# Scratch-buffer placement, PE warm-up and modulation pacing across the hybrid mixer and the start of attention

A Trainium2 kernel in Tile, reviewed for correctness before it was run.

## The reference

~~~python
import math
import jax, jax.numpy as jnp
from jax import lax
import numpy as np
D_MODEL = 1024
BATCH = 1
SEQ = 512
DEPTH = 2
EPS = 1e-6
D_FF = -(-8 * D_MODEL // (3 * 256)) * 256
POOL_WINDOWS = (2, 4, 8, 16)
POOL_WIDTH = D_MODEL // 2
POOL_GROUP = POOL_WIDTH // len(POOL_WINDOWS)
HGRN_HEADS = 4
HGRN_DK = 128
HGRN_DV = (D_MODEL // 2) // HGRN_HEADS
HGRN_CHUNK = 64
HGRN_KW = HGRN_HEADS * HGRN_DK
HGRN_VW = HGRN_HEADS * HGRN_DV
HYB_IN = POOL_WIDTH + 2 * HGRN_KW + 2 * HGRN_VW
HYB_OUT = POOL_WIDTH + HGRN_VW
DIL_GROUPS = ((128, 1), (512, 4), (2048, 16))
ATT_HEADS_PER_GROUP = 8
ATT_HEAD_DIM = 64
ATT_GROUP_WIDTH = ATT_HEADS_PER_GROUP * ATT_HEAD_DIM
N_ATT_HEADS = len(DIL_GROUPS) * ATT_HEADS_PER_GROUP
ATT_QKV = 3 * len(DIL_GROUPS) * ATT_GROUP_WIDTH
ATT_OUT = ATT_GROUP_WIDTH
REL_BUCKETS = 32
REL_MAX_DIST = 2048
N_HYB = (DEPTH + 1) // 2
N_ATT = DEPTH // 2
kernel_name = 'hybrid_pool_hgrn2_dilated_attn_trunk'
def rms_norm(x, gain):
    xf = x.astype(jnp.float32)
    y = xf * lax.rsqrt(jnp.mean(xf * xf, axis=-1, keepdims=True) + EPS)
    return (y * gain.astype(jnp.float32)).astype(x.dtype)
def t5_bucket(dist):
    max_exact = REL_BUCKETS // 2
    df = jnp.maximum(dist, 1).astype(jnp.float32)
    large = max_exact + (jnp.log(df / max_exact) / math.log(REL_MAX_DIST / max_exact)
                         * (REL_BUCKETS - max_exact)).astype(jnp.int32)
    large = jnp.minimum(large, REL_BUCKETS - 1)
    return jnp.where(dist < max_exact, dist, large)
def pool_mixer(u, w, scale):
    B, S, _ = u.shape
    uf = u.astype(jnp.float32)
    wmax = max(POOL_WINDOWS)
    cs = jnp.cumsum(uf, axis=1)
    cs_pad = jnp.pad(cs, ((0, 0), (wmax, 0), (0, 0)))
    pos = jnp.arange(S)
    diffs = []
    for gi, win in enumerate(POOL_WINDOWS):
        sl = slice(gi * POOL_GROUP, (gi + 1) * POOL_GROUP)
        window_sum = cs[:, :, sl] - cs_pad[:, wmax - win: wmax - win + S, sl]
        count = jnp.minimum(pos + 1, win).astype(jnp.float32)[None, :, None]
        diffs.append(window_sum / count - uf[:, :, sl])
    d = jnp.stack(diffs, axis=2)
    y = jnp.einsum('bsgc,gcd->bsgd', d, w.astype(jnp.float32)).reshape(B, S, POOL_WIDTH)
    return (y * scale.astype(jnp.float32)).astype(u.dtype)
def hgrn2_mixer(q_raw, f_raw, v_raw, g_raw, lb, out_gain):
    B, S, _ = q_raw.shape
    H, K, V, C = HGRN_HEADS, HGRN_DK, HGRN_DV, HGRN_CHUNK
    n = S // C
    q = jax.nn.silu(q_raw.astype(jnp.float32)).reshape(B, S, H, K)
    z = f_raw.astype(jnp.float32).reshape(B, S, H, K)
    lb = lb.astype(jnp.float32).reshape(H, K)
    log_f = jnp.logaddexp(jnp.log(lb), jnp.log1p(-lb) + jax.nn.log_sigmoid(z))
    k = (1.0 - lb) * jax.nn.sigmoid(-z)
    v = v_raw.astype(jnp.float32).reshape(B, S, H, V)
    def chunks(t):
        return t.reshape(B, n, C, H, t.shape[-1]).transpose(1, 0, 3, 2, 4)
    qc, kc, vc, lfc = chunks(q), chunks(k), chunks(v), chunks(log_f)
    bc = jnp.cumsum(lfc, axis=3)
    causal = jnp.tril(jnp.ones((C, C), dtype=bool))
    def step(state, inp):
        qt, kt, vt, bt = inp
        b_last = bt[:, :, -1:, :]
        o_inter = jnp.einsum('bhtk,bhkv->bhtv', qt * jnp.exp(bt), state)
        rel = jnp.where(causal[:, :, None], bt[:, :, :, None, :] - bt[:, :, None, :, :], -jnp.inf)
        a = jnp.einsum('bhtsk,bhsk->bhts', qt[:, :, :, None, :] * jnp.exp(rel), kt)
        o_intra = jnp.einsum('bhts,bhsv->bhtv', a, vt)
        k_dec = kt * jnp.exp(b_last - bt)
        state = (jnp.exp(b_last[:, :, 0, :, None]) * state
                 + jnp.einsum('bhsk,bhsv->bhkv', k_dec, vt))
        return state, o_inter + o_intra
    state0 = jnp.zeros((B, H, K, V), jnp.float32)
    _, o = lax.scan(step, state0, (qc, kc, vc, bc))
    o = o.transpose(1, 0, 3, 2, 4).reshape(B, S, H, V)
    o = rms_norm(o, out_gain) * jax.nn.silu(g_raw.astype(jnp.float32).reshape(B, S, H, V))
    return o.reshape(B, S, HGRN_VW).astype(q_raw.dtype)
def _to_strided(t, dil, blk):
    B, S, H, E = t.shape
    L = S // dil
    nb = -(-L // blk)
    t = t.reshape(B, L, dil, H, E).transpose(0, 2, 1, 3, 4)
    t = jnp.pad(t, ((0, 0), (0, 0), (0, nb * blk - L), (0, 0), (0, 0)))
    return t.reshape(B, dil, nb, blk, H, E)
def _from_strided(t, S):
    B, dil, nb, blk = t.shape[:4]
    tail = t.shape[4:]
    L = S // dil
    t = t.reshape(B, dil, nb * blk, *tail)[:, :, :L]
    return jnp.moveaxis(t, 1, 2).reshape(B, S, *tail)
def dilated_group_attention(q, k, v, win, dil, bias_table):
    S = q.shape[1]
    blk = win // dil
    qs = _to_strided(q * ATT_HEAD_DIM ** -0.5, dil, blk)
    ks = _to_strided(k, dil, blk)
    vs = _to_strided(v, dil, blk)
    nb = qs.shape[2]
    def with_prev(t):
        prev = jnp.pad(t[:, :, :-1], ((0, 0), (0, 0), (1, 0), (0, 0), (0, 0), (0, 0)))
        return jnp.concatenate([prev, t], axis=3)
    kk, vv = with_prev(ks), with_prev(vs)
    qi = jnp.arange(blk)[:, None]
    ki = jnp.arange(2 * blk)[None, :]
    dist = blk + qi - ki
    band = (dist >= 0) & (dist <= blk)
    bias = bias_table[t5_bucket(jnp.maximum(dist, 0) * dil)].astype(jnp.float32).transpose(2, 0, 1)
    has_prev = (jnp.arange(nb) > 0)[:, None, None] | (ki >= blk)[None]
    mask = band[None] & has_prev
    s = jnp.einsum('brnqhe,brnkhe->brnhqk', qs, kk) + bias
    s = jnp.where(mask[None, None, :, None], s, -jnp.inf)
    m = jnp.max(s, axis=-1, keepdims=True)
    p = jnp.exp(s - m)
    l = jnp.sum(p, axis=-1, keepdims=True)
    mt = jnp.moveaxis(m, 3, 4)
    lt = jnp.moveaxis(l, 3, 4)
    o = jnp.einsum('brnhqk,brnkhe->brnqhe', p, vv) / lt
    return _from_strided(o, S), _from_strided(mt, S), _from_strided(lt, S)
def dilated_attention_mixer(qkv, rel_bias):
    B, S, _ = qkv.shape
    G, Hg = len(DIL_GROUPS), ATT_HEADS_PER_GROUP
    t = qkv.astype(jnp.float32).reshape(B, S, 3, G, Hg, ATT_HEAD_DIM)
    outs, maxes, dens = [], [], []
    for gi, (win, dil) in enumerate(DIL_GROUPS):
        o, m, l = dilated_group_attention(t[:, :, 0, gi], t[:, :, 1, gi], t[:, :, 2, gi], win, dil,
                                          rel_bias[:, gi * Hg:(gi + 1) * Hg])
        outs.append(o)
        maxes.append(m)
        dens.append(l)
    o_all = jnp.stack(outs)
    m_all = jnp.stack(maxes)
    l_all = jnp.stack(dens)
    w = l_all * jnp.exp(m_all - jnp.max(m_all, axis=0, keepdims=True))
    o = jnp.sum(w * o_all, axis=0) / jnp.sum(w, axis=0)
    return o.reshape(B, S, ATT_OUT).astype(qkv.dtype)
def swiglu(h, w_in, w_out):
    a, b = jnp.split(h @ w_in, 2, axis=-1)
    return (jax.nn.silu(a) * b) @ w_out
def modulation(c, w, b):
    return jnp.split(jax.nn.silu(c) @ w + b, 3, axis=-1)
def sandwich(x, mod, g_pre, g_post, fn):
    shift, scale, gate = mod
    h = rms_norm(x, g_pre) * (1.0 + scale[:, None]) + shift[:, None]
    return x + gate[:, None] * rms_norm(fn(h), g_post)
def setup_inputs(seed: int = 0) -> dict:
    key = jax.random.key(seed)
    ks = jax.random.split(key, 17)
    def nrm(k, shape, scale):
        return jax.random.normal(k, shape, jnp.float32) * scale
    D = D_MODEL
    return {
        'x': nrm(ks[0], (BATCH, SEQ, D), 1.0),
        'c': nrm(ks[1], (BATCH, D), 1.0),
        'ada_w': nrm(ks[2], (DEPTH, 2, D, 3 * D), D ** -0.5),
        'ada_b': nrm(ks[3], (DEPTH, 2, 3 * D), 0.01),
        'norm_pre': 1.0 + nrm(ks[4], (DEPTH, 2, D), 0.1),
        'norm_post': 1.0 + nrm(ks[5], (DEPTH, 2, D), 0.1),
        'ffn_w_in': nrm(ks[6], (DEPTH, D, 2 * D_FF), D ** -0.5),
        'ffn_w_out': nrm(ks[7], (DEPTH, D_FF, D), D_FF ** -0.5),
        'hyb_w_in': nrm(ks[8], (N_HYB, D, HYB_IN), D ** -0.5),
        'hyb_w_out': nrm(ks[9], (N_HYB, HYB_OUT, D), HYB_OUT ** -0.5),
        'pool_w': nrm(ks[10], (N_HYB, len(POOL_WINDOWS), POOL_GROUP, POOL_GROUP), POOL_GROUP ** -0.5),
        'pool_scale': 1.0 + nrm(ks[11], (N_HYB, POOL_WIDTH), 0.1),
        'hgrn_lb_logits': nrm(ks[12], (N_HYB, HGRN_KW), 1.0),
        'hgrn_out_norm': 1.0 + nrm(ks[13], (N_HYB, HGRN_DV), 0.1),
        'att_w_qkv': nrm(ks[14], (N_ATT, D, ATT_QKV), D ** -0.5),
        'att_w_out': nrm(ks[15], (N_ATT, ATT_OUT, D), ATT_OUT ** -0.5),
        'rel_bias': nrm(ks[16], (REL_BUCKETS, N_ATT_HEADS), 0.5),
    }
def reference(x, c, ada_w, ada_b, norm_pre, norm_post, ffn_w_in, ffn_w_out, hyb_w_in, hyb_w_out,
              pool_w, pool_scale, hgrn_lb_logits, hgrn_out_norm, att_w_qkv, att_w_out, rel_bias):
    lb_cum = jnp.cumsum(jax.nn.softmax(hgrn_lb_logits.astype(jnp.float32), axis=0), axis=0)
    lower_bounds = jnp.maximum(lb_cum - lb_cum[:1], 0.0)
    split_at = [POOL_WIDTH, POOL_WIDTH + HGRN_KW, POOL_WIDTH + 2 * HGRN_KW, POOL_WIDTH + 2 * HGRN_KW + HGRN_VW]
    for layer in range(DEPTH):
        j = layer // 2
        if layer % 2 == 0:
            def mixer(h, j=j):
                u, qr, fr, vr, gr = jnp.split(h @ hyb_w_in[j], split_at, axis=-1)
                y = jnp.concatenate([pool_mixer(u, pool_w[j], pool_scale[j]),
                                     hgrn2_mixer(qr, fr, vr, gr, lower_bounds[j], hgrn_out_norm[j])], axis=-1)
                return y @ hyb_w_out[j]
        else:
            def mixer(h, j=j):
                return dilated_attention_mixer(h @ att_w_qkv[j], rel_bias) @ att_w_out[j]
        def ffn(h, l=layer):
            return swiglu(h, ffn_w_in[l], ffn_w_out[l])
        x = sandwich(x, modulation(c, ada_w[layer, 0], ada_b[layer, 0]), norm_pre[layer, 0], norm_post[layer, 0], mixer)
        x = sandwich(x, modulation(c, ada_w[layer, 1], ada_b[layer, 1]), norm_pre[layer, 1], norm_post[layer, 1], ffn)
    return x
_drawn_inputs = setup_inputs
def setup_inputs(seed=0):
    import zlib
    import numpy as np
    out = dict(_drawn_inputs(seed))
    spreads = {}
    factors = {}
    for name, (base, spread) in spreads.items():
        noise = np.random.default_rng([zlib.crc32(name.encode()), seed]).standard_normal(out[name].shape)
        drawn = base * np.exp(spread * noise) if base else spread * noise
        out[name] = __import__('jax').numpy.asarray(drawn.astype(out[name].dtype))
    for name, factor in factors.items():
        out[name] = (out[name] * factor).astype(out[name].dtype)
    return out
~~~

## The kernel before

This version passed the check below.

Parts that the change does not touch are left out, as marked.

~~~python
import math
from contextlib import ExitStack
import numpy as np
import concourse.bacc as bacc
import concourse.bass as bass
import concourse.tile as tile
from concourse import mybir
from concourse._compat import with_exitstack
from concourse.bass_utils import run_bass_kernel_spmd
F32 = mybir.dt.float32
F32R = mybir.dt.float32r
I32 = mybir.dt.int32
AF = mybir.ActivationFunctionType
ALU = mybir.AluOpType
P = 128
D = 1024
ND = D // P
T = 512
HT = T // 2
D_FF = 2816
NF = D_FF // P
EPS = 1e-6
HEADS = 4
WINDOWS = (2, 4, 8, 16)
PADW = 16
GROUPS = ((128, 1), (512, 4), (2048, 16))
BUCKETS = 32
MAX_DIST = 2048
MASKED = -1e30
KA = D + 1
LEVELS = (1, 2, 4, 8, 16)
W0 = 259
VEC0, VEC1 = 383, 255
UNIT = 512
F_UNITS = 24
T_UNITS = 8
R_UNITS = 14
O_UNITS = 4
O_OFF, H_OFF = 28, 8
SWING = (4, 4, 4, 4)
SWING2 = (4, 4, 4)
N_SWING2 = sum(SWING2)
AHEAD_OPS = 3
ENDS = ((8, ((29, ''), (40, ''), (85, ''), (107, ''), (121, ''), (131, 'p'), (131, '')), ((42, 'p'), (76, 'pd'), (116, 'd'), (143, ''), (166, ''), (177, 'p'), (197, 'd'))), (7, ((18, ''), (35, ''), (78, ''), (100, ''), (109, ''), (109, 'p'), (118, '')), ((35, ''), (41, 'pdd'), (78, ''), (119, ''), (124, ''), (124, ''), (124, 'd'))), (4, ((1, ''), (11, ''), (45, ''), (74, ''), (77, 'dp'), (77, 'p'), (77, '')), ((64, 'd'), (88, 'pd'), (88, 'd'), (155, ''), (169, ''), (171, ''), (175, ''))), (4, ((19, 'p'), (38, ''), (85, '')), ()))
WARM = 9, 5, 7
HEAD = 8
PRE = 1
LAST_WARM = 3, 5
ADA = 12, 16
EARLY = 7
class Arena:
    def __init__(self):
        self.clock = 0
        self.closed = {"h"}
        self.tiles, self.used, self.free_at = {}, {}, {}
    def add(self, name, tile, units):
        self.tiles[name] = tile
        self.used[name] = [False] * units
        self.free_at[name] = [0] * units
    def drop(self, name):
        assert not any(self.used[name]), name
        for d in (self.tiles, self.used, self.free_at):
            del d[name]
    def free_units(self, name=None):
        return sum(not u for n, t in self.used.items() for u in t if (n not in self.closed if name is None else name == n))
    def alloc(self, units, only=None):
        best = None
        for name, used in self.used.items():
            if name[0] not in only or (len(only) > 1 and name in self.closed) if only else name in self.closed:
                continue
            n = len(used)
            for s in range(0, n - units + 1, 1 if units == 1 else 2):
                if any(used[s : s + units]):
                    continue
                whole = units == 1 and name != "t" and not used[min(s ^ 1, n - 1)]
                key = (whole, max(self.free_at[name][s : s + units]), name, s)
                if best is None or key < best:
# ... lines 78 to 81 left out
        for i in range(s, s + units):
            self.used[name][i] = True
        return (name, s, units)
    def get(self, units, only=None):
        r = self.alloc(units, only)
        assert r is not None, (units, self.free_units(), {n: "".join(".x"[u] for u in v) for n, v in self.used.items()})
        return r
    def free(self, r):
# ... lines 90 to 136 left out
def level_masks():
# ... lines 138 to 142 left out
    m = np.tile(m, (1, 4, 8))
    return np.ascontiguousarray(m.transpose(1, 0, 2).reshape(P, -1))
@with_exitstack
def trunk(ctx: ExitStack, tc: tile.TileContext, a: dict, out: bass.AP, last: int = 3):
    nc = tc.nc
    pe, act, dve, pool, sp = nc.tensor, nc.scalar, nc.vector, nc.gpsimd, nc.sync
    sb = ctx.enter_context(tc.tile_pool(name="sb", bufs=1))
    adp = ctx.enter_context(tc.tile_pool(name="ad", bufs=3))
    psp = ctx.enter_context(tc.tile_pool(name="ps", bufs=1, space=bass.MemoryType.PSUM))
    drp = ctx.enter_context(tc.tile_pool(name="dr", bufs=1, space=bass.MemoryType.DRAM))
    ar, rr, tr = Arena(), Arena(), Arena()
    tr.add("t", sb.tile([P, T_UNITS * UNIT], F32, tag="t", name="t"), T_UNITS)
    ar.add("f", sb.tile([P, F_UNITS * UNIT], F32, tag="f", name="f"), F_UNITS)
    rr.add("r", sb.tile([P, R_UNITS * UNIT], F32R, tag="r", name="r"), R_UNITS)
    rr.add("o", sb.tile([P, O_UNITS * UNIT + 48], F32R, tag="o", name="o")[:, O_OFF : O_OFF + O_UNITS * UNIT], O_UNITS)
    ctx.enter_context(tc.tile_pool(name="far", bufs=1, side="right")).tile([P, 24], F32, tag="pad", name="pad")
    swings = [{"pool": None, "of": None, "units": u, "name": z, "side": side} for z, u, side in (("s", SWING, "left"), ("z", SWING2, "right"))]
    n_swing = [0]
    def swing_to(*arenas):
# ... lines 162 to 168 left out
        for z, arena in change:
# ... lines 170 to 172 left out
            z["of"], z["pool"] = arena, tc.tile_pool(name=f"swing{n_swing[0]}", bufs=1, side=z["side"], reuse_waits="tile")
            p = z["pool"].__enter__()
            for i, u in enumerate(z["units"]):
                name = f"{z['name']}{i}"
                t = p.tile([P, u * UNIT], F32 if arena is ar else F32R, tag=name, name=f"swing{n_swing[0]}_{i}")
                arena.add(name, t, u)
    bk = Banks([psp.tile([P, 512], F32, tag=f"bank{i}", name=f"bank{i}") for i in range(8)])
    cst = sb.tile([P, 512], F32, tag="cst", name="cst")
# ... lines 181 to 209 left out
    SYNC = mybir.DependencyInfo(mybir.DependencyClass.Sync, mybir.DependencyReason.DATA)
    NOSYNC = mybir.DependencyInfo(mybir.DependencyClass.NoSync, mybir.DependencyReason.DATA)
    def mm(bank, o, lhsT, rhs, start, stop):
# ... lines 213 to 217 left out
        else:
            tc.add_manual_dep(ins, first_of[bank], NOSYNC, reason="the bank's flags")
        return i
    def after(d, lag=3):
        if len(marks) >= lag:
            tc.add_manual_dep(d.ins, marks[-lag], NOSYNC, reason="no sooner than it is of use")
# ... lines 224 to 316 left out
    sil = sb.tile([P, KA], F32, tag="sil", name="sil")
    def ada_load(i):
        if i in ada["loaded"] or i < ada["next"] or i >= 96:
            return
        t = adp.tile([P, KA], F32, tag="ada", name="ada_w")
        d = sp.dma_start(t, a["ada"][i])
        if i >= 16:
            after(d)
        ada["loaded"][i] = t
    def ada_half(k):
# ... lines 327 to 332 left out
        ada["next"] = i + 1
        return dve.scalar_tensor_tensor(w, w, 1.0, sil, ALU.mult, ALU.mult, accum_out=mods[:, s, 2 * j + k : 2 * j + k + 1])
    def ada_step(until):
        if ada["at"] >= min(until, 48):
            return
# ... lines 338 to 340 left out
        if j == 7:
            sc = mods[:, s, 0:16].rearrange("p (k two) -> p k two", two=2)[:, :, 0]
            dve.scalar_tensor_tensor(s1[:, s, :], sc, 1.0, npre[:, s, :], ALU.add, ALU.mult)
        elif j == 11:
            dve.tensor_tensor(gp[:, s, :], mods[:, s, 16:24], npost[:, s, :], ALU.mult)
        ada["at"] += 1
    def scale_of(k):
        dve.scalar_tensor_tensor(s1[:, 0, k : k + 1], mods[:, 0, 2 * k : 2 * k + 1], 1.0, npre[:, 0, k : k + 1], ALU.add, ALU.mult)
    def shift(s, k):
        return mods[:, s, 2 * k + 1 : 2 * k + 2]
# ... lines 351 to 353 left out
    h_t = sb.tile([P, H_OFF + 2 * ND * T], F32R, tag="h", name="h")[:, H_OFF:]
    h_hi, h_lo = (h_t[:, i * ND * T : (i + 1) * ND * T].rearrange("p (k t) -> p k t", k=ND) for i in range(2))
    hold(pe, act, dve, sp)
    c_r = tr.get(2)
    c_row = tr.ap(c_r)[0:1, :]
    sp.dma_start(c_row, a["c"])
    for k in range(ND):
        sp.dma_start(xT[:, k, :], a["x"][k])
    sp.dma_start(vecs, a["vecs"])
    sp.dma_start(ident, a["ident"])
    ada_load(0)
    ada_load(1)
    load_next()
    ada_load(2)
    load_next()
    dve.memset(ones, 1.0)
    dve.memset(mhalf, -0.5)
    dve.memset(sil[:, D : D + 1], 1.0)
    dve.memset(small, 1.0)
    act.activation(c_row, c_row, AF.Silu)
    c_banks = [bk.get() for _ in range(2)]
    for i, b in enumerate(c_banks):
        mm(b, bk[b], small[0:1, 0:1].broadcast_to([1, P]), c_row[:, i * T : (i + 1) * T], True, True)
    warm_r = ar.get(1)
    warm = ar.ap(warm_r, P)
    pool.memset(warm, 0.0)
    def keep_warm(n, b=None, of=None):
        own = b is None
        b = bk.get() if own else b
        of = warm if of is None else of
        for _ in range(n):
            mm(b, bk[b][:, 0:P], of, of, True, True)
        if own:
            bk.free(b)
    tr.free(c_r)
    newest_rstd = [None]
    def rstd(sums, n, cols):
        v = col(cols)
        dve.tensor_scalar(v, sums, 1.0 / n, EPS, ALU.mult, ALU.add)
        r = col(cols)
        newest_rstd[0] = pool.tensor_tensor(r, v, mhalf[:, 0:cols], ALU.pow).ins.name
        return r
    def spread(bank, r, cols):
        for c in range(cols):
            mm(bank, bk[bank][:, c * P : (c + 1) * P], r[:, c : c + 1].broadcast_to([P, P]), ident, c == 0, c == cols - 1)
    acc = None
    for k in range(ND):
# ... lines 401 to 404 left out
        else:
            dve.tensor_tensor(tr.ap(acc), tr.ap(acc), tr.ap(sq), ALU.add)
            tr.free(sq)
    for i, cb in enumerate(c_banks):
        act.activation(sil[:, i * T : (i + 1) * T], bk[cb], AF.Copy)
        bk.free(cb)
    keep_warm(WARM[0])
    b = bk.get()
    for c in range(4):
        mm(b, bk[b][:, c : c + 1], tr.ap(acc)[:, c * P : (c + 1) * P], ones, c == 0, c == 3)
    tr.free(acc)
    ada_half(0)
    ada_load(3)
    scale_of(0)
    r = rstd(bk[b][:, 0:4], D, 4)
    tc.add_manual_dep(ada_half(1).ins, newest_rstd[0], SYNC, reason="they would slow each other down")
    ada_load(4)
    bk.free(b)
    keep_warm(WARM[1])
    rb_bank = bk.get()
    spread(rb_bank, r, 4)
    rb_r = tr.get(1)
    us_rs = [tr.get(1) for _ in range(2)]
    keep_warm(WARM[2])
    ar.free(warm_r)
    banks8 = [bk.get() for _ in range(7)]
    masks_r = ar.get(3)
    masks = ar.ap(masks_r).bitcast(I32).rearrange("p (l c) -> p l c", l=6)
    for k in range(ND):
        u = tr.ap(us_rs[k % 2])
        rows = tr.ap(rb_r) if k else bk[rb_bank]
        dve.scalar_tensor_tensor(u, xT[:, k, :], s1[:, 0, k : k + 1], rows, ALU.mult, ALU.mult)
        hi, lo = weights(w_qf + k)
        act.activation(h_hi[:, k, :], u, AF.Identity, bias=shift(0, k))
        if k == 0:
            act.activation(tr.ap(rb_r), bk[rb_bank], AF.Copy)
            bk.free(rb_bank)
            banks8.append(bk.get())
        ada["at"] = k + 1
        if k + 1 < ND:
            ada_half(0)
            ada_load(2 * k + 5)
        for _ in range(1 + k % 2):
            load_next()
        dve.scalar_tensor_tensor(h_lo[:, k, :], u, shift(0, k), h_hi[:, k, :].bitcast(F32), ALU.add, ALU.subtract)
        if k + 1 < ND:
            ada_half(1)
            ada_load(2 * k + 6)
            scale_of(k + 1)
            split_next()
        if k == 6:
            sp.dma_start(ar.ap(masks_r), a["masks"])
        passes = ((hi, h_hi), (lo, h_hi), (hi, h_lo))
        order = [(n, f) for n in range(3) for f in range(8)]
        for n, f in order:
            (w, z), b = passes[n], banks8[f]
            mm(b, bk[b], w[:, f * P : (f + 1) * P], z[:, k, :], k == 0 and n == 0, k == ND - 1 and n == 2)
        weights_done(w_qf + k)
    for z in (rb_r, *us_rs):
        tr.free(z)
    release()
    def project(i, bank, halves=None, done=True):
        hi, lo = weights(i)
        cols = slice(0, T) if halves is None else slice(halves * HT, (halves + 1) * HT)
        o = bk[bank][:, cols]
        for k in range(ND):
            wh, wl = hi[:, k * P : (k + 1) * P], lo[:, k * P : (k + 1) * P]
            mm(bank, o, wh, h_hi[:, k, cols], k == 0, False)
            mm(bank, o, wh, h_lo[:, k, cols], False, False)
            mm(bank, o, wl, h_hi[:, k, cols], False, k == ND - 1)
        if done:
            weights_done(i)
    def split_into(hi, lo, src):
        act.activation(hi, src, AF.Copy)
        sub(lo, src, hi.bitcast(F32))
    def advance(chain):
        return next(chain, False)
    def interleave(work, chain, plan, begun=False):
        plan = list(plan)
        busy[0] = True
        if not begun:
            advance(chain)
        for n, _ in enumerate(work):
            while plan and n >= plan[0][0]:
                for by in plan.pop(0)[1]:
                    split_next(1, {"p": pool, "d": dve}[by])
                advance(chain)
        while advance(chain):
            pass
        busy[0] = False
    def finish_half(s, hf, banks4):
# ... lines 496 to 499 left out
        row = bk[b0][:, 0:HT]
        rows = row.unsqueeze(1).broadcast_to([P, 2, HT])
        halves = lambda i: bk[banks4[i]].rearrange("p (k t) -> p k t", k=2)
        pair = lambda i: slice(2 * i, 2 * i + 2)
        def square(src):
            r = tr.get(1)
# ... lines 506 to 730 left out
    def project_head(s, base, n, chain):
        banks = []
        def some(hf):
            banks.append([bk.get() for _ in range(n // 2)] if hf else banks_a)
            cols = slice(hf * HT, (hf + 1) * HT)
            for first in range(0, n, 3):
                group = range(first, min(first + 3, n))
                hls = [weights(base + i) for i in group]
                for k in range(ND):
                    for i, (hi, lo) in zip(group, hls):
                        b = banks[hf][i // 2]
                        wh, wl = hi[:, k * P : (k + 1) * P], lo[:, k * P : (k + 1) * P]
                        o = bk[b][:, (i % 2) * HT : (i % 2 + 1) * HT]
                        for n_pass, (w, z) in enumerate(((wh, h_hi), (wh, h_lo), (wl, h_hi))):
                            mm(b, o, w, z[:, k, cols], k == 0 and n_pass == 0 and i % 2 == 0, k == ND - 1 and n_pass == 2)
                            yield
        banks_a = [bk.get() for _ in range(n // 2)]
# ... lines 748 to 753 left out
        return banks
    qp_r, ks_r, f_r = ([ar.get(2, z) for _ in range(2)] for z in ("s", "s", "z"))
    T2 = 2 * T
    QP, KS, FT = ([ar.ap(x) for x in y] for y in (qp_r, ks_r, f_r))
    e, q1, lb, lb1 = (lbw[:, 4 * i : 4 * i + 4] for i in range(4))
    after(dve.tensor_tensor(e, lbl, lbl, ALU.subtract), 2)
    act.activation(e, e, AF.Exp)
    dve.reciprocal(q1, e)
    dve.tensor_tensor(e, e, q1, ALU.mult)
    dve.tensor_tensor(lb, e, e, ALU.subtract)
    dve.tensor_scalar(lb, lb, 0.0, None, ALU.max)
    dve.tensor_scalar(lb1, lb, -1.0, 1.0, ALU.mult, ALU.add)
    for h in range(4):
        act.activation(QP[h // 2][:, (h % 2) * T : (h % 2 + 1) * T], bk[banks8[h]], AF.Silu)
        bk.free(banks8[h])
    for h in range(4):
        b = banks8[4 + h]
        sl = slice((h % 2) * T, (h % 2 + 1) * T)
        act.activation(FT[h // 2][:, sl], bk[b], AF.Sigmoid)
        act.activation(KS[h // 2][:, sl], bk[b], AF.Sigmoid, scale=-1.0)
        bk.free(b)
        act.activation(FT[h // 2][:, sl], FT[h // 2][:, sl], AF.Identity, bias=lb[:, h : h + 1], scale=lb1[:, h : h + 1])
        act.activation(KS[h // 2][:, sl], KS[h // 2][:, sl], AF.Copy, scale=lb1[:, h : h + 1])
    acc_r = [ar.get(1) for _ in range(1)]
    accs = [ar.ap(acc_r[0])[:, pr * 256 : (pr + 1) * 256] for pr in range(2)]
    A_r = [ar.get(2, "s") for _ in range(2)]
    A = [ar.ap(r).rearrange("p (n t) -> p n t", n=8) for r in A_r]
    pool.memset(ar.ap(acc_r[0]), 0.0)
    for pr in range(2):
        pool.memset(ar.ap(A_r[pr]), 0.0)
    TT = [FT[0], FT[1]]
    TN = [T2, T2]
    def level(pr, li):
        b = bk.get()
        for n in range(8):
            for j in range(4):
                o = n * P + 32 * j
                pe_o = bk[b][32 * j : 32 * j + 32, n * 32 : n * 32 + 32]
                pe.matmul(pe_o, KS[pr][:, o : o + 32], QP[pr][:, o : o + 32], start=True, stop=True, tile_position=(0, 32 * j), skip_group_check=True)
        dve.copy_predicated(accs[pr], masks[:, li, :], bk[b][:, 0:256])
        bk.free(b)
    def grow(pr, L):
# ... lines 796 to 799 left out
        kv = KS[pr].rearrange("p (n two l) -> p n two l", two=2, l=L)[:, :, 0, :]
        dve.tensor_tensor(qv, qv, t_first.unsqueeze(2).broadcast_to([P, n, L]), ALU.mult)
        dve.tensor_tensor(kv, kv, t_second.unsqueeze(2).broadcast_to([P, n, L]), ALU.mult)
        home = tr if L == 64 else ar
        r = tr.get(1) if L == 64 else ar.get(1, "z")
        dve.tensor_tensor(home.ap(r, n), t_first, t_second, ALU.mult)
        if TN[pr] == T2:
            ar.free(f_r[pr])
        else:
            ar.free(t_regions[pr])
        t_regions[pr] = r
        TT[pr] = home.ap(r, n)
        TN[pr] = n
    t_regions = [None, None]
    far_t = sb.tile([P, 160], F32, tag="far", name="far")
    far, one_row = far_t[:, 0:32], far_t[:, 32:160]
    pool.memset(far, -1e28)
    pool.memset(one_row, 1.0)
    skewed, stores = [], []
    def biases():
        n_all = VEC0 + 2 * VEC1
        r0, r1, r2 = ar.get(2, "z"), ar.get(2, "z"), ar.get(1)
        hot, vec, rel = ar.ap(r0, n_all)[0:BUCKETS, :], ar.ap(r1, n_all)[0:8, :], ar.ap(r2)[0:BUCKETS, 0:24]
        after(sp.dma_start(hot, a["hot"]), 2)
        after(sp.dma_start(vec, a["vmask"]), 2)
        after(sp.dma_start(rel, a["rel"]), 2)
        at = 0
        for g, n in enumerate((VEC0, VEC1, VEC1)):
            b = bk.get()
            pe.matmul(bk[b][0:8, 0:n], rel[:, 8 * g : 8 * g + 8], hot[:, at : at + n], start=True, stop=True)
            dve.tensor_tensor(vec[:, at : at + n], bk[b][0:8, 0:n], vec[:, at : at + n], ALU.add)
            bk.free(b)
            rows, skew, width, c0 = ((32, 4, W0, 0), (P, 1, P, W0 + P), (P, 1, P, W0))[g]
            d = drp.tile([8, n], F32, tag=f"row{g}", name=f"row{g}")
            stores.append((d, vec[:, at : at + n]))
            for q in range(P // rows):
                skewed.append((slice(q * rows, (q + 1) * rows), slice(c0, c0 + width), d[0:1, 0:1], skew, rows, n, width))
            at += n
        for r in (r0, r2):
# ... lines 839 to 847 left out
    def first_level(pr):
        level(pr, 0)
        dve.tensor_tensor(QP[pr], QP[pr], FT[pr], ALU.mult)
    def second_level(pr):
        level(pr, 1)
# ... lines 853 to 856 left out
    vb = [bk.get() for _ in range(4)]
    def values_block(kk):
        hi, lo = weights(w_v + kk)
        for k in (2 * kk, 2 * kk + 1):
            wh, wl = hi[:, (k % 2) * T : (k % 2 + 1) * T], lo[:, (k % 2) * T : (k % 2 + 1) * T]
            for c in range(4):
                hh, hl = h_hi[:, k, c * P : (c + 1) * P], h_lo[:, k, c * P : (c + 1) * P]
                mm(vb[c], bk[vb[c]], hh, wh, k == 0, False)
                mm(vb[c], bk[vb[c]], hl, wh, False, False)
                mm(vb[c], bk[vb[c]], hh, wl, False, k == ND - 1)
        weights_done(w_v + kk)
    for kk in range(4):
        values_block(kk)
        ada_step(ADA[0])
        if kk == 1:
            both(first_level)
        elif kk == 2:
            both(second_level)
    v_r = ar.get(4, "s")
    V = ar.ap(v_r).rearrange("p (c f) -> p c f", c=4)
    for c in range(4):
        act.activation(V[:, c, :], bk[vb[c]], AF.Copy)
        bk.free(vb[c])
    both(next_level, 2, 2)
    U_w = PADW + T
    u_r = ar.get(5)
    U = ar.ap(u_r, 4 * U_w).rearrange("p (g t) -> p g t", g=4)
    pool.memset(U[:, :, 0:PADW], 0.0)
    rc_t = sb.tile([P, 4 * PADW + 8], F32, tag="rc", name="rc")[:, 0 : 4 * PADW]
    rc = rc_t.rearrange("p (g t) -> p g t", g=4)
    after(sp.dma_start(rc_t, a["rcount"]), 2)
    pw_r = ar.get(1)
    after(sp.dma_start(ar.ap(pw_r), a["pool_w"]), 2)
    pwh_r, pwl_r = rr.get(1), rr.get(1)
    pw_hi, pw_lo = rr.ap(pwh_r), rr.ap(pwl_r)
    split_into(pw_hi, pw_lo, ar.ap(pw_r))
    ar.free(pw_r)
    w1_r, w2_r = ar.get(2, "z"), ar.get(2, "z")
    ws = [ar.ap(w1_r, U_w), ar.ap(w2_r, U_w)]
    for z in ws:
        pool.memset(z[:, 0:PADW], 0.0)
    mix_r = [None] * 8
    parts = [None] * 4
    def mixed(g):
        b = bk.get()
        project(w_u + g, b)
        act.activation(U[:, g, PADW:], bk[b], AF.Copy)
        bk.free(b)
    def means(g):
# ... lines 906 to 914 left out
        u = U[:, g, PADW:]
        dve.scalar_tensor_tensor(dd, cur[:, PADW:], 1.0 / win, u, ALU.mult, ALU.subtract)
        edge = cur[:, PADW : PADW + win]
        dve.tensor_tensor(dd[:, 0:win], edge, rc[:, g, 0:win], ALU.mult)
        dve.tensor_tensor(dd[:, 0:win], dd[:, 0:win], u[:, 0:win], ALU.subtract)
        dh_r, dl_r = rr.get(1), rr.get(1)
        split_into(rr.ap(dh_r), rr.ap(dl_r), dd)
        parts[g] = (d_r, dh_r, dl_r)
    def pooled(g):
        d_r, dh_r, dl_r = parts[g]
        dd, dh, dl = ar.ap(d_r), rr.ap(dh_r), rr.ap(dl_r)
        b = bk.get()
        cs = slice(g * P, (g + 1) * P)
        mm(b, bk[b], pw_hi[:, cs], dh, True, False)
        mm(b, bk[b], pw_hi[:, cs], dl, False, False)
        mm(b, bk[b], pw_lo[:, cs], dh, False, True)
        for q in (dh_r, dl_r):
            rr.free(q)
        act.activation(dd, bk[b], AF.Copy, scale=pscale[:, g : g + 1])
        bk.free(b)
        mix_r[g] = d_r
    def weights_32(pr):
        for j in range(4):
            ps = slice(32 * j, 32 * j + 32)
            act.activation(A[pr][ps, :, 32 * j : 32 * j + 32], accs[pr][ps, :].rearrange("p (n t) -> p n t", n=8), AF.Copy)
    def blocks_64(pr):
        b = bk.get()
        for n in range(8):
            for i in range(2):
                o = n * P + 64 * i
                pe.matmul(bk[b][64 * i : 64 * i + 32, n * 32 : n * 32 + 32], KS[pr][:, o : o + 32], QP[pr][:, o + 32 : o + 64], start=True, stop=True, tile_position=(0, 64 * i), skip_group_check=True)
        for i in range(2):
            ps = slice(64 * i, 64 * i + 32)
            act.activation(A[pr][ps, :, 64 * i + 32 : 64 * i + 64], bk[b][ps, 0:256].rearrange("p (n t) -> p n t", n=8), AF.Copy)
        bk.free(b)
        grow(pr, 32)
    def blocks_128(pr):
        b = bk.get()
        for n in range(8):
            o = n * P
            pe.matmul(bk[b][0:64, n * 64 : n * 64 + 64], KS[pr][:, o : o + 64], QP[pr][:, o + 64 : o + 128], start=True, stop=True, skip_group_check=True)
        act.activation(A[pr][0:64, :, 64:128], bk[b][0:64, :].rearrange("p (n t) -> p n t", n=8), AF.Copy)
        bk.free(b)
        grow(pr, 64)
    g_rs0 = []
    def gate(h):
        b = bk.get()
        project(w_g + h, b)
        g_rs0.append(ar.get(1, "f"))
        act.activation(ar.ap(g_rs0[h]), bk[b], AF.Silu)
        bk.free(b)
    kst_rs, S_rs = [], []
    ob_of, o_of = {}, {}
    def keys_back(h):
        pr, hh = divmod(h, 2)
        if h < 2:
            kst_rs.append(tr.get(1))
            S_rs.append(tr.get(1))
        b = bk.get()
        for c in range(3):
            o = hh * T + c * P
            pe.transpose(bk[b][:, c * P : (c + 1) * P], KS[pr][:, o : o + P], ident)
        act.activation(tr.ap(kst_rs[h % 2], 3 * P), bk[b][:, 0 : 3 * P], AF.Copy)
        bk.free(b)
    def states(h):
        pr, hh = divmod(h, 2)
        kst, S = tr.ap(kst_rs[h % 2], 3 * P), tr.ap(S_rs[h % 2], 3 * P)
        b = bk.get()
        for c in range(3):
            mm(b, bk[b][:, c * P : (c + 1) * P], kst[:, c * P : (c + 1) * P], V[:, c, h * P : (h + 1) * P], c == 0, c == 2)
        dve.tensor_copy(S[:, 0:P], bk[b][:, 0:P])
        for c in range(1, 3):
            tot = TT[pr][:, hh * 4 + c : hh * 4 + c + 1]
            dve.scalar_tensor_tensor(S[:, c * P : (c + 1) * P], S[:, (c - 1) * P : c * P], tot, bk[b][:, c * P : (c + 1) * P], ALU.mult, ALU.add)
        bk.free(b)
        ob = ob_of[h] = bk.get()
        for c in range(4):
            cs = slice(c * P, (c + 1) * P)
            mm(ob, bk[ob][:, cs], A[pr][:, hh * 4 + c, :], V[:, c, h * P : (h + 1) * P], c == 0, c == 0)
    def outputs(h):
        pr, hh = divmod(h, 2)
        S, ob = tr.ap(S_rs[h % 2], 3 * P), ob_of[h]
        for c in range(1, 4):
            cs = slice(c * P, (c + 1) * P)
            mm(ob, bk[ob][:, cs], QP[pr][:, hh * T + c * P : hh * T + (c + 1) * P], S[:, (c - 1) * P : c * P], False, True)
        o_r = o_of[h] = tr.get(1)
        o = tr.ap(o_r)
        sums = col(4)
        for c in range(4):
            cs = slice(c * P, (c + 1) * P)
            act.activation(o[:, cs], bk[ob][:, cs], AF.Square, accum_out=sums[:, c : c + 1])
        r = rstd(sums, P, 4)
        tiles = lambda z: z.rearrange("p (c v) -> p c v", c=4)
        dve.tensor_tensor(tiles(o), tiles(bk[ob]), r.unsqueeze(2).broadcast_to([P, 4, P]), ALU.mult)
        bk.free(ob)
    def gated_head(h):
        o = tr.ap(o_of[h])
        b = bk.get()
        for c in range(4):
            cs = slice(c * P, (c + 1) * P)
            pe.transpose(bk[b][:, cs], o[:, cs], ident)
        tr.free(o_of[h])
        y_r = ar.get(1, "f")
        dve.scalar_tensor_tensor(ar.ap(y_r), bk[b], ogain, ar.ap(g_rs0[h]), ALU.mult, ALU.mult)
        bk.free(b)
        mix_r[4 + h] = y_r
    mixed(0)
    both(next_level, 3, 4)
    means(0)
    mixed(1)
    both(next_level, 4, 8)
    means(1)
    mixed(2)
    pooled(0)
    both(next_level, 5, 16)
    both(weights_32)
    ar.free(acc_r[0])
    ar.free(masks_r)
    mixed(3)
    both(blocks_64)
    means(2)
    pooled(1)
    ahead.update(load=9, split=4, f=4)
    gate(0)
    both(blocks_128)
    means(3)
    for r in (u_r, w1_r, w2_r):
        ar.free(r)
    ada_step(ADA[1])
    gate(1)
    pooled(2)
    keys_back(0)
    keys_back(1)
    ada_step(ADA[1])
    gate(2)
    pooled(3)
    rr.free(pwh_r)
    rr.free(pwl_r)
    states(0)
    states(1)
    ada_step(ADA[1])
    if last >= 2:
        for to, of in stores:
            after(sp.dma_start(to, of), 1)
        ar.free(vec_r)
    ahead.update(load=14, split=4, f=4, r=0)
    gate(3)
    outputs(0)
    outputs(1)
    keys_back(2)
    keys_back(3)
    ada_step(ADA[1])
    out_banks = [bk.get() for _ in range(4)]
    def between(i):
        if i == 0:
            gated_head(0)
            states(2)
        elif i == 1:
            gated_head(1)
            states(3)
        elif i == 2:
            outputs(2)
            outputs(3)
            swing_to(ar, rr)
        elif i == 4:
            gated_head(2)
            gated_head(3)
        if i < 4:
            ada_step(20)
    def end_of_mixer():
        release()
        for r in (*qp_r, *ks_r, *A_r, v_r, *g_rs0):
            ar.free(r)
        for r in (*t_regions, *kst_rs, *S_rs):
            tr.free(r)
        while ada["at"] < 20:
            ada_step(20)
        share[0] = 3
        swing_to(rr, rr)
        ahead.update(load=14, split=14, f=2, r=4)
    none = lambda: None
    chain = out_project(0, w_ho, 8, mix_r, 20, (out_banks, EARLY, end_of_mixer, none, none, between))
    def ffn(s, layer, ada_until, chain):
        base = w_fi[layer]
        n_head = HEAD
        ahead.update(load=n_head, split=n_head - 1, f=4, r=0)
# ... lines 1101 to 1105 left out
        def gated(ab, bb):
            sa, g = tr.get(1), ar.get(1, "z" if len(g_rs) < N_SWING2 else "f")
            for cols, a, b in zip(((0, T),) if len(ab) == 1 else ((0, HT), (HT, T)), ab, bb):
                cols = slice(*cols)
                act.activation(tr.ap(sa)[:, cols], a, AF.Silu)
                dve.tensor_tensor(ar.ap(g)[:, cols], tr.ap(sa)[:, cols], b, ALU.mult)
            tr.free(sa)
            g_rs.append(g)
        for f in range(NF):
            if f < n_head // 2:
# ... lines 1116 to 1121 left out
            project(base + 2 * f + 1, bb)
            ada_step(ada_until)
            gated([bk[ba]], [bk[bb]])
            bk.free(ba)
# ... lines 1126 to 1130 left out
    N_QK = 6
    def attention(s, chain):
# ... lines 1133 to 1136 left out
        def keep_qk(i, r, y, half=None):
            o = ar.ap(r)
            if i == 1:
                o = o if half is None else o[:, half * HT : (half + 1) * HT]
            else:
                o = o.rearrange("p (r i) -> p r i", r=4)
                o = o if half is None else o[:, :, half * HT // 4 : (half + 1) * HT // 4]
                y = y.rearrange("p (i r) -> p r i", r=4)
            if i % 2 == 0:
                act.activation(o, y, AF.Copy, scale=0.125)
            else:
                dve.tensor_copy(o, y)
        head_rs = []
        for i in range(N_QK):
            r = ar.get(1)
            for hf in range(2):
                keep_qk(i, r, bk[head_banks[hf][i // 2]][:, (i % 2) * HT : (i % 2 + 1) * HT], hf)
            head_rs.append(r)
        for z in head_banks:
            for b in z:
                bk.free(b)
        ahead.update(load=5, split=3, f=8, r=0)
        biases_of = {}
        def load_biases(pair):
            r = ar.get(3)
            t = ar.ap(r, 2 * (W0 + 256)).rearrange("p (h n) -> p h n", h=2)
            for rows, cols, base, step, n, pitch, width in skewed:
                of = bass.AP(base.tensor, base.offset + 2 * pair * pitch, [[step, n], [pitch, 2], [1, width]])
                sp.dma_start(t[rows, :, cols], of)
            biases_of[pair] = (r, t)
        v_rs = [ar.get(4, "sz") for _ in range(3)]
        VV = [ar.ap(r).rearrange("p (c f) -> p c f", c=4) for r in v_rs]
        pt_rs = [ar.get(4, "sz") for _ in range(2)]
        PT = [ar.ap(r).rearrange("p (s r q) -> p s r q", s=4, r=4) for r in pt_rs]
        halves_of = [slice(64 * hh, 64 * hh + 64) for hh in range(2)]
        qk_of = {0: head_rs, 1: [], 2: [], 3: []}
        by_place = lambda z: z.rearrange("p (r i) -> p r i", r=4)
        two = lambda z: z.rearrange("p (s n) -> p s n", s=2)
        weights_of = {}
        def values(g):
            vb = [bk.get() for _ in range(4)]
            for kk in range(4):
                hi, lo = weights(w_av + 4 * g + kk)
                for k in (2 * kk, 2 * kk + 1):
                    wh, wl = hi[:, (k % 2) * T : (k % 2 + 1) * T], lo[:, (k % 2) * T : (k % 2 + 1) * T]
                    for c in range(4):
# ... lines 1183 to 1186 left out
                        b = vb[c]
                        mm(b, bk[b], hh, wh, k == 0, False)
                        mm(b, bk[b], hl, wh, False, False)
                        mm(b, bk[b], hh, wl, False, k == ND - 1)
                weights_done(w_av + 4 * g + kk)
                ada_step(44)
                if kk == 3:
                    for c in range(4):
                        act.activation(VV[g][:, c, :], bk[vb[c]], AF.Copy)
                        bk.free(vb[c])
                yield
        def queries_and_keys(pair):
            for i in range(6):
                b = bk.get()
                project(w_qk2 + pair * 6 + i - N_QK, b)
                ada_step(44)
                r = ar.get(1)
                keep_qk(i, r, bk[b])
                bk.free(b)
                qk_of[pair].append(r)
                yield
        def fillers():
            for g in range(3):
                yield from values(g)
            for pair in range(1, 4):
                yield from queries_and_keys(pair)
        fill = fillers()
        def fill_in(n=1):
            for _ in range(n):
                next(fill)
        def scores(pair, r):
            q0, k0, q1, k1, q2, k2 = (ar.ap(z) for z in qk_of[pair])
            bias_r, bias_t = biases_of[pair]
            banks2 = [bk.get() for _ in range(2)]
            qv = q0.rearrange("p (r j i) -> p r j i", r=4, j=4)
# ... lines 1222 to 1261 left out
        def transposed(r):
            for hh in range(2):
# ... lines 1264 to 1270 left out
                bk.free(b)
        def weighted(pair, b, first, end):
            todo = []
            for kb in range(4):
# ... lines 1275 to 1293 left out
        o_rs = []
        def output(pair):
            b = bk.get()
            weighted(pair, b, 0, 4)
# ... lines 1298 to 1360 left out
_INS = (
# ... lines 1362 to 1383 left out
def build(nc, last=3):
    a = {}
    for name, shape in _INS:
        a[name] = nc.dram_tensor(name, shape, F32, kind="ExternalInput").ap()
    out = nc.dram_tensor("out", (2, 4, P, 2, HT), F32, kind="ExternalOutput").ap()
# ... lines 1389 to 1447 left out
~~~

## The change

The edit retunes a two-layer trunk that already passes. Four zero matmuls now run before the conditioning row is broadcast, so TensorE warms up earlier. The masks, mask accumulator and gate rows move to the `t` arena, and the key and state scratch moves to the `z` swing tiles, which relieves `f`. The pooling matmuls run later, the modulation steps are spread differently, and attention's first bias block plus four of its six head rows go into `s` so that the biases can arrive early.

~~~diff
--- before.py
+++ after.py
@@ -41,13 +41,14 @@
 SWING2 = (4, 4, 4)
 N_SWING2 = sum(SWING2)
 AHEAD_OPS = 3
 ENDS = ((8, ((29, ''), (40, ''), (85, ''), (107, ''), (121, ''), (131, 'p'), (131, '')), ((42, 'p'), (76, 'pd'), (116, 'd'), (143, ''), (166, ''), (177, 'p'), (197, 'd'))), (7, ((18, ''), (35, ''), (78, ''), (100, ''), (109, ''), (109, 'p'), (118, '')), ((35, ''), (41, 'pdd'), (78, ''), (119, ''), (124, ''), (124, ''), (124, 'd'))), (4, ((1, ''), (11, ''), (45, ''), (74, ''), (77, 'dp'), (77, 'p'), (77, '')), ((64, 'd'), (88, 'pd'), (88, 'd'), (155, ''), (169, ''), (171, ''), (175, ''))), (4, ((19, 'p'), (38, ''), (85, '')), ()))
-WARM = 9, 5, 7
+PREWARM = 4
+WARM = 13, 5, 7
 HEAD = 8
 PRE = 1
 LAST_WARM = 3, 5
-ADA = 12, 16
+ADA = 14, 15
 EARLY = 7
 class Arena:
     def __init__(self):
         self.clock = 0
@@ -371,13 +372,15 @@
     dve.memset(sil[:, D : D + 1], 1.0)
     dve.memset(small, 1.0)
     act.activation(c_row, c_row, AF.Silu)
     c_banks = [bk.get() for _ in range(2)]
-    for i, b in enumerate(c_banks):
-        mm(b, bk[b], small[0:1, 0:1].broadcast_to([1, P]), c_row[:, i * T : (i + 1) * T], True, True)
     warm_r = ar.get(1)
     warm = ar.ap(warm_r, P)
     pool.memset(warm, 0.0)
+    for _ in range(PREWARM):
+        mm(c_banks[1], bk[c_banks[1]][:, 0:P], warm, warm, True, True)
+    for i, b in enumerate(c_banks):
+        mm(b, bk[b], small[0:1, 0:1].broadcast_to([1, P]), c_row[:, i * T : (i + 1) * T], True, True)
     def keep_warm(n, b=None, of=None):
         own = b is None
         b = bk.get() if own else b
         of = warm if of is None else of
@@ -427,10 +430,10 @@
     us_rs = [tr.get(1) for _ in range(2)]
     keep_warm(WARM[2])
     ar.free(warm_r)
     banks8 = [bk.get() for _ in range(7)]
-    masks_r = ar.get(3)
-    masks = ar.ap(masks_r).bitcast(I32).rearrange("p (l c) -> p l c", l=6)
+    masks_r = tr.get(3)
+    masks = tr.ap(masks_r).bitcast(I32).rearrange("p (l c) -> p l c", l=6)
     for k in range(ND):
         u = tr.ap(us_rs[k % 2])
         rows = tr.ap(rb_r) if k else bk[rb_bank]
         dve.scalar_tensor_tensor(u, xT[:, k, :], s1[:, 0, k : k + 1], rows, ALU.mult, ALU.mult)
@@ -452,9 +455,9 @@
             ada_load(2 * k + 6)
             scale_of(k + 1)
             split_next()
         if k == 6:
-            sp.dma_start(ar.ap(masks_r), a["masks"])
+            sp.dma_start(tr.ap(masks_r), a["masks"])
         passes = ((hi, h_hi), (lo, h_hi), (hi, h_lo))
         order = [(n, f) for n in range(3) for f in range(8)]
         for n, f in order:
             (w, z), b = passes[n], banks8[f]
@@ -773,13 +776,13 @@
         act.activation(KS[h // 2][:, sl], bk[b], AF.Sigmoid, scale=-1.0)
         bk.free(b)
         act.activation(FT[h // 2][:, sl], FT[h // 2][:, sl], AF.Identity, bias=lb[:, h : h + 1], scale=lb1[:, h : h + 1])
         act.activation(KS[h // 2][:, sl], KS[h // 2][:, sl], AF.Copy, scale=lb1[:, h : h + 1])
-    acc_r = [ar.get(1) for _ in range(1)]
-    accs = [ar.ap(acc_r[0])[:, pr * 256 : (pr + 1) * 256] for pr in range(2)]
+    acc_r = [tr.get(1) for _ in range(1)]
+    accs = [tr.ap(acc_r[0])[:, pr * 256 : (pr + 1) * 256] for pr in range(2)]
     A_r = [ar.get(2, "s") for _ in range(2)]
     A = [ar.ap(r).rearrange("p (n t) -> p n t", n=8) for r in A_r]
-    pool.memset(ar.ap(acc_r[0]), 0.0)
+    pool.memset(tr.ap(acc_r[0]), 0.0)
     for pr in range(2):
         pool.memset(ar.ap(A_r[pr]), 0.0)
     TT = [FT[0], FT[1]]
     TN = [T2, T2]
@@ -866,9 +869,10 @@
                 mm(vb[c], bk[vb[c]], hh, wl, False, k == ND - 1)
         weights_done(w_v + kk)
     for kk in range(4):
         values_block(kk)
-        ada_step(ADA[0])
+        for _ in range(2 - kk // 2):
+            ada_step(ADA[0])
         if kk == 1:
             both(first_level)
         elif kk == 2:
             both(second_level)
@@ -959,27 +963,27 @@
     g_rs0 = []
     def gate(h):
         b = bk.get()
         project(w_g + h, b)
-        g_rs0.append(ar.get(1, "f"))
-        act.activation(ar.ap(g_rs0[h]), bk[b], AF.Silu)
+        g_rs0.append(tr.get(1))
+        act.activation(tr.ap(g_rs0[h]), bk[b], AF.Silu)
         bk.free(b)
     kst_rs, S_rs = [], []
     ob_of, o_of = {}, {}
     def keys_back(h):
         pr, hh = divmod(h, 2)
         if h < 2:
-            kst_rs.append(tr.get(1))
-            S_rs.append(tr.get(1))
+            kst_rs.append(ar.get(1, "z"))
+            S_rs.append(ar.get(1, "z"))
         b = bk.get()
         for c in range(3):
             o = hh * T + c * P
             pe.transpose(bk[b][:, c * P : (c + 1) * P], KS[pr][:, o : o + P], ident)
-        act.activation(tr.ap(kst_rs[h % 2], 3 * P), bk[b][:, 0 : 3 * P], AF.Copy)
+        act.activation(ar.ap(kst_rs[h % 2], 3 * P), bk[b][:, 0 : 3 * P], AF.Copy)
         bk.free(b)
     def states(h):
         pr, hh = divmod(h, 2)
-        kst, S = tr.ap(kst_rs[h % 2], 3 * P), tr.ap(S_rs[h % 2], 3 * P)
+        kst, S = ar.ap(kst_rs[h % 2], 3 * P), ar.ap(S_rs[h % 2], 3 * P)
         b = bk.get()
         for c in range(3):
             mm(b, bk[b][:, c * P : (c + 1) * P], kst[:, c * P : (c + 1) * P], V[:, c, h * P : (h + 1) * P], c == 0, c == 2)
         dve.tensor_copy(S[:, 0:P], bk[b][:, 0:P])
@@ -992,9 +996,9 @@
             cs = slice(c * P, (c + 1) * P)
             mm(ob, bk[ob][:, cs], A[pr][:, hh * 4 + c, :], V[:, c, h * P : (h + 1) * P], c == 0, c == 0)
     def outputs(h):
         pr, hh = divmod(h, 2)
-        S, ob = tr.ap(S_rs[h % 2], 3 * P), ob_of[h]
+        S, ob = ar.ap(S_rs[h % 2], 3 * P), ob_of[h]
         for c in range(1, 4):
             cs = slice(c * P, (c + 1) * P)
             mm(ob, bk[ob][:, cs], QP[pr][:, hh * T + c * P : hh * T + (c + 1) * P], S[:, (c - 1) * P : c * P], False, True)
         o_r = o_of[h] = tr.get(1)
@@ -1014,9 +1018,9 @@
             cs = slice(c * P, (c + 1) * P)
             pe.transpose(bk[b][:, cs], o[:, cs], ident)
         tr.free(o_of[h])
         y_r = ar.get(1, "f")
-        dve.scalar_tensor_tensor(ar.ap(y_r), bk[b], ogain, ar.ap(g_rs0[h]), ALU.mult, ALU.mult)
+        dve.scalar_tensor_tensor(ar.ap(y_r), bk[b], ogain, tr.ap(g_rs0[h]), ALU.mult, ALU.mult)
         bk.free(b)
         mix_r[4 + h] = y_r
     mixed(0)
     both(next_level, 3, 4)
@@ -1027,30 +1031,27 @@
     mixed(2)
     pooled(0)
     both(next_level, 5, 16)
     both(weights_32)
-    ar.free(acc_r[0])
-    ar.free(masks_r)
+    tr.free(acc_r[0])
+    tr.free(masks_r)
     mixed(3)
     both(blocks_64)
     means(2)
-    pooled(1)
     ahead.update(load=9, split=4, f=4)
     gate(0)
+    pooled(1)
     both(blocks_128)
     means(3)
     for r in (u_r, w1_r, w2_r):
         ar.free(r)
     ada_step(ADA[1])
     gate(1)
-    pooled(2)
     keys_back(0)
     keys_back(1)
     ada_step(ADA[1])
     gate(2)
-    pooled(3)
-    rr.free(pwh_r)
-    rr.free(pwl_r)
+    pooled(2)
     states(0)
     states(1)
     ada_step(ADA[1])
     if last >= 2:
@@ -1062,8 +1063,11 @@
     outputs(0)
     outputs(1)
     keys_back(2)
     keys_back(3)
+    pooled(3)
+    rr.free(pwh_r)
+    rr.free(pwl_r)
     ada_step(ADA[1])
     out_banks = [bk.get() for _ in range(4)]
     def between(i):
         if i == 0:
@@ -1074,19 +1078,23 @@
             states(3)
         elif i == 2:
             outputs(2)
             outputs(3)
+            for r in (*kst_rs, *S_rs):
+                ar.free(r)
             swing_to(ar, rr)
         elif i == 4:
             gated_head(2)
             gated_head(3)
         if i < 4:
             ada_step(20)
+        if i == 3:
+            ada_step(20)
     def end_of_mixer():
         release()
-        for r in (*qp_r, *ks_r, *A_r, v_r, *g_rs0):
+        for r in (*qp_r, *ks_r, *A_r, v_r):
             ar.free(r)
-        for r in (*t_regions, *kst_rs, *S_rs):
+        for r in (*t_regions, *g_rs0):
             tr.free(r)
         while ada["at"] < 20:
             ada_step(20)
         share[0] = 3
@@ -1145,11 +1153,12 @@
             if i % 2 == 0:
                 act.activation(o, y, AF.Copy, scale=0.125)
             else:
                 dve.tensor_copy(o, y)
+        first_biases = ar.get(3, "s")
         head_rs = []
         for i in range(N_QK):
-            r = ar.get(1)
+            r = ar.get(1, "f" if i < 2 else "s")
             for hf in range(2):
                 keep_qk(i, r, bk[head_banks[hf][i // 2]][:, (i % 2) * HT : (i % 2 + 1) * HT], hf)
             head_rs.append(r)
         for z in head_banks:
@@ -1157,13 +1166,15 @@
                 bk.free(b)
         ahead.update(load=5, split=3, f=8, r=0)
         biases_of = {}
         def load_biases(pair):
-            r = ar.get(3)
+            r = ar.get(3) if pair else first_biases
             t = ar.ap(r, 2 * (W0 + 256)).rearrange("p (h n) -> p h n", h=2)
             for rows, cols, base, step, n, pitch, width in skewed:
                 of = bass.AP(base.tensor, base.offset + 2 * pair * pitch, [[step, n], [pitch, 2], [1, width]])
-                sp.dma_start(t[rows, :, cols], of)
+                d = sp.dma_start(t[rows, :, cols], of)
+                if not pair:
+                    after(d, 1)
             biases_of[pair] = (r, t)
         v_rs = [ar.get(4, "sz") for _ in range(3)]
         VV = [ar.ap(r).rearrange("p (c f) -> p c f", c=4) for r in v_rs]
         pt_rs = [ar.get(4, "sz") for _ in range(2)]
~~~

## The check

The check is the build for the chip, then a run in the instruction-level simulator with its race detector on. The run must end, and the outputs must be finite and agree with the reference within bounds. The ways it can end:

A. it passes
B. a data race: two accesses to the same memory (SBUF, PSUM or DRAM) that nothing orders, a PSUM bank conflict among them
C. a semaphore race: a wait that different increments can meet, or an increment or clear that is not ordered with a wait and can change what the wait sees
D. deadlock or hang: instructions wait on each other for ever, whether the build finds the cycle, the simulator stops, or the run times out
E. NaN or inf turns up in an output or on the way
F. wrong values: finite, but they differ from the reference by more than the check allows
G. a read of memory that was never written or still holds another tile's data, or an access out of bounds
H. the build refuses the kernel: no space, an operand or instruction that the hardware rules do not allow, or a check of the builder such as low-precision accumulation
I. the chip stops the program with an error

## The review, before the run

**`t` arena (8 units): the place most likely to run out.**
- `masks_r = tr.get(3)` needs three adjacent units from an even start. `c_r` used 0–1. If the part of the square loop left out takes one unit per trip, `acc` is 2 and the squares rotate over 3–7, then 0 and 1. The oldest-freed rule then gives `rb_r` unit 3 and `us_rs` units 4 and 5. Units 0–2 are free, so the masks fit there.
- `acc_r` makes four units in use once `rb_r` and `us_rs` are freed. Both masks and accumulator are freed after `both(weights_32)`, before the first gate.
- Later counts: `gate(0)` 1, two totals from `grow(pr, 64)` 3, `gate(1)` 4, `gate(2)` 5, `gate(3)` 6, `outputs(0)` 7, `outputs(1)` 8. That is exactly full.
- The old version also peaked at 8 here: kst 2, S 2, totals 2, o 2. The trace through `between` is identical: 7, 6, 8, 6. `end_of_mixer` frees `t_regions` and `g_rs0`, which returns it to zero.

**`z` tiles (12 units) and the swing.**
- kst and S take four units after `w1_r` and `w2_r` are freed. The running totals have already left `z` for `t`, so only `vec_r` (2) remains. The count is 6 of 12.
- `drop` asserts that nothing is used when `swing_to(ar, rr)` runs. `vec_r` is freed after the stores. The new `for r in (*kst_rs, *S_rs): ar.free(r)` follows `outputs(3)`, the last reader.
- There is no double free, since these names left the list in `end_of_mixer`. The new pool waits on the old tile's accessors, which all come earlier in program order, so no cycle appears.

**`rr` pieces held longer.**
- Delaying `pooled` keeps at most two pairs of `dh`/`dl` plus the two pool weights: 6 of 18 units. Twelve remain, which is three split weights.
- The singles fill a half-used pair first, so pairs do not fragment. `pooled(1)` now frees two units just before `means(3)` takes two.
- `mix_r[3]` is set before `out_project`.

**Attention placement: least trust, because the swing call and weight loader are not shown.**
- If `s` has just been swung to `ar`, its `free_at` values are all zero. `first_biases` takes s0[0:3], head row 2 takes s0[3], and rows 3–5 take s1[0:3].
- The three `v_rs` and two `pt_rs` need five whole tiles. Exactly s2, s3, z0, z1 and z2 remain. Any unit still held in `z` would trip the assertion in `get`.
- The FFN's `g` rows should be gone by then, and the old code needed the same five whole tiles.
- A related risk is `u_r = ar.get(5)`, which needs five adjacent units in `f`. The loads now fall on other units there. `f` has four units less pressure, and oldest-first reuse tends to keep free space contiguous.

**Fresh-tile reads.**
- Moving data from a long-lived tile to a swung tile could expose unwritten bytes. kst and S write and read only 3·P columns.
- The bias block's 2×515 columns are covered by the three groups' widths 259, 128 and 128 over all partitions. The head rows are written in both halves.

**Pre-warm.** `warm` is memset before use. The four matmuls start and stop in `c_banks[1]`. The real broadcast then writes the whole bank with `start=True`, which by the Trainium skill's "PSUM — Partial Sum Buffer" page clears the bits and overwrites. The sum is untouched.

**Modulation count.** It starts at 8. The value blocks add 2+2+1+1, reaching 14. `ADA[1]` brings 15, and `between` adds 4 plus 1 at `i == 3`, reaching 20. Column 11 (`gp`) and column 19 (`s1` for the FFN) both precede their use, and the `while` loop backs this up.

**Ordering.** All moved data stays in Tile-tracked tiles, with no hand-made semaphore. `after(d, 1)` only adds an ordering edge of a kind already used on the bias stores. DRAM addresses and arithmetic are unchanged.

Chances: A 76%, B 3%, C 1%, D 5%, E 1%, F 2%, G 3%, H 8%, I 1%.
Forecast: A.

## The result

The version passed the check. It also gave the right result on a Trainium2 chip.

## Which parts matter

Each of these was run through the same check:

- the change without its part at lines 45 to 380 (from `WARM = 9, 5, 7`) of the kernel before: passed the check

## Why

The version passed. Most of the change moves scratch data between arenas, so the main dangers were a refused allocation or a value overwritten while still needed.

**`t` arena.** `T_UNITS = 8`. In the code shown, once the masks and `acc_r` are freed, `gate(0)` holds 1 and `grow(pr, 64)` adds 2. `gate(1)` to `gate(3)` bring it to 6, and `outputs(0)` and `outputs(1)` to 8. `gated_head(0)` and `gated_head(1)` free two rows before `outputs(2)` and `outputs(3)` take two. The old peak was also 8, with key and state scratch where the gates now stand. Leaving `kst_rs` and `S_rs` in `t` while moving the gates there would have asked for four more units and tripped the assertion in `get`. This is not run.

**Swing tiles `z`.** `S` has its last reader in `outputs(3)`. The new `for r in (*kst_rs, *S_rs): ar.free(r)` stands after it and before `swing_to(ar, rr)`. `drop` asserts `not any(self.used[name])`. Leaving these frees in `end_of_mixer` would have left four units marked used at the swing, presumably stopping the build. This is not run, and the body of `swing_to` is not shown.

**Attention tiles.** `first_biases` takes three units of `s` and head rows 2 to 5 take four, seven in all. If the `s` tiles have just been added, their `free_at` is zero and the key in `alloc` packs those seven into two tiles. Two `s` tiles and three `z` tiles stay whole for the five four-unit requests of `v_rs` and `pt_rs`. Putting all six head rows in `s` would make nine units, spread over three tiles. Only four whole tiles would remain for five requests. This is not run.

**Pre-warm bank.** `pool.memset(warm, 0.0)` precedes the four matmuls into `c_banks[1]`, and Tile orders that read after the write. The conditioning row is broadcast into the same bank afterwards, over all 512 columns, with its start flag set. The Trainium skill's "PSUM — Partial Sum Buffer" page says such a matmul clears the bits and overwrites, so the zeros do not survive. Placing the warm-up after the broadcast would have zeroed 128 columns that `act.activation(sil[:, i * T : (i + 1) * T], bk[cb], AF.Copy)` reads. This is not run.

**Modulation steps.** The main loop leaves `ada["at"]` at 8. The value blocks add 2, 2, 1 and 1, reaching 14. `ADA[1]` allows one more, and `between` adds five, reaching 20. The loop `while ada["at"] < 20` covers any shortfall.

**What the run with a part left out shows.** It left out the change's part at lines 45 to 380, which holds the new warm-up and `ADA` constants and the pre-warm matmuls. It passed too. With `ADA = 12, 16` kept, the extra calls return early through `if ada["at"] >= min(until, 48)`, and the count is again 12, 16, 20. The new placements therefore do not depend on the new warm-up or pacing values.

**What stays open.** No run isolates any one placement, so the unit numbers above are inferences from the allocator. The swing, the weight loader and the rest of the output chain are partly left out above. Whether `u_r = ar.get(5)` had room to spare is unknown; it only found its five units. Nothing shown measures any gain in speed.

## On a chip

The result states that this version also gave the right values on a Trainium2 chip, which a simulator pass alone does not show. The Trainium skill's "PSUM — Partial Sum Buffer" page says the PSUM bits persist from earlier kernels on a core; the changed warm-up and broadcast matmuls pass their start flag as true. Whether the pre-warm matmuls lift the array clock sooner is a timing matter that nothing shown settles.

## The review in hindsight

The forecast of A was right. What decided it was counting each moved buffer against its arena: eight of eight units in `t`, `z` emptied before `swing_to(ar, rr)`, and exactly five whole tiles left for `v_rs` and `pt_rs`. The pre-warm overwrite and the modulation count of 14, 15, 20 were also worked out from the code.

Two steps were weaker than they read. "The old code needed the same five whole tiles" does not close the doubt, because the old bias block and head rows were not bound to `s`, and where they landed is not shown. The new version forces seven units into `s`, so it needs every tile of `z` whole, and the old need does not prove that they are.

"oldest-first reuse tends to keep free space contiguous" is a tendency, not a count, for the five adjacent units of `u_r`. The pass shows they were found. The lines that would allow a full count are partly left out above, and the review listed this risk under the heading it trusted least.

## What to carry to other kernels

When scratch buffers move between hand-managed arenas, recount the peak of the arena that receives them. Then find the last reader of each moved buffer and check that its free stands after that reader and before any step that drops the tile. For multi-unit requests count whole tiles and adjacent units, not just free units. For a throwaway matmul into a bank, check that nothing in that bank is still needed or accumulating, and that the real one is ordered after it, covers all its columns and partitions, and starts a new group.
